# Rescheduling the hand-over from the gate phase to the value phase on VectorE and ScalarE: tail dots, rounding of the first expert values and weights, and the GELU of `hid`

A Trainium2 kernel in raw Bass, reviewed for correctness before it was run.

## The reference

~~~python
import math
import jax
import jax.numpy as jnp
from jax import lax
import numpy as np
D_MODEL = 1024
BATCH = 1
SEQ = 512
DEPTH = 1
DEC_BATCH = 8
DEC_SEQ = 4
PAST_LEN = 256
PAGE_SIZE = 128
HEAD_DIM = 64
N_HEADS_FOX = 8
N_HEADS_DIL = 8
W_FOX = N_HEADS_FOX * HEAD_DIM
W_DIL = N_HEADS_DIL * HEAD_DIM
D_MIX = W_FOX + W_DIL
N_IN = 3 * W_FOX + 3 * W_DIL + N_HEADS_FOX
DIL_CONFIGS = ((128, 1), (512, 4), (2048, 16))
MAX_WINDOW = 2048
Q_BLOCK = 128
N_BUCKETS = 32
MAX_DISTANCE = 2048
N_KEYS = 128
N_EXPERTS = N_KEYS * N_KEYS
PEER_HEADS = 8
PEER_TOPK = 16
D_QUERY = 256
PEER_BLOCK = 256
RMS_EPS = 1e-6
FORGET_BIAS_INIT = 3.0
kernel_name = "hymba_fox_dilated_peer_step"
def rmsnorm(x, g):
    x32 = x.astype(jnp.float32)
    y = x32 * lax.rsqrt(jnp.mean(x32 * x32, axis=-1, keepdims=True) + RMS_EPS)
    return (y * g.astype(jnp.float32)).astype(x.dtype)
def t5_bucket(dist):
    exact = N_BUCKETS // 2
    d32 = jnp.maximum(dist, 1).astype(jnp.float32)
    large = exact + (jnp.log(d32 / exact) / math.log(MAX_DISTANCE / exact) * (N_BUCKETS - exact)).astype(jnp.int32)
    return jnp.where(dist < exact, dist, jnp.minimum(large, N_BUCKETS - 1))
def dilation_bias(rel_bias, window, dil):
    span = window // dil
    dist = jnp.arange(span + 1, dtype=jnp.int32) * dil
    return rel_bias[t5_bucket(dist)].astype(jnp.float32)
def split_projection(xn, w_in, b_f):
    z = xn @ w_in
    lead = z.shape[:-1]
    cuts = [W_FOX, 2 * W_FOX, 3 * W_FOX, 3 * W_FOX + W_DIL, 3 * W_FOX + 2 * W_DIL, 3 * W_FOX + 3 * W_DIL]
    qa, ka, va, qb, kb, vb, fz = jnp.split(z, cuts, axis=-1)
    fox = lambda t: t.reshape(*lead, N_HEADS_FOX, HEAD_DIM)
    dil = lambda t: t.reshape(*lead, N_HEADS_DIL, HEAD_DIM)
    logf = jax.nn.log_sigmoid(fz.astype(jnp.float32) + b_f.astype(jnp.float32))
    return fox(qa), fox(ka), fox(va), dil(qb), dil(kb), dil(vb), logf
def fox_prompt(q, k, v, logf):
    b, s, h, dh = q.shape
    nb = s // Q_BLOCK
    scale = dh ** -0.5
    k32 = k.astype(jnp.float32)
    v32 = v.astype(jnp.float32)
    cum_t = jnp.cumsum(logf, axis=1).transpose(0, 2, 1)
    q_blocks = q.reshape(b, nb, Q_BLOCK, h, dh).transpose(1, 0, 2, 3, 4)
    c_blocks = cum_t.reshape(b, h, nb, Q_BLOCK).transpose(2, 0, 1, 3)
    k_pos = jnp.arange(s)
    def block(args):
        qi, ci, bi = args
        sc = jnp.einsum("bqhd,bkhd->bhqk", qi.astype(jnp.float32), k32) * scale
        sc = sc + ci[..., :, None] - cum_t[:, :, None, :]
        q_pos = bi * Q_BLOCK + jnp.arange(Q_BLOCK)
        sc = jnp.where(k_pos[None, :] <= q_pos[:, None], sc, -jnp.inf)
        p = jax.nn.softmax(sc, axis=-1)
        return jnp.einsum("bhqk,bkhd->bqhd", p, v32)
    o = lax.map(block, (q_blocks, c_blocks, jnp.arange(nb)))
    return o.transpose(1, 0, 2, 3, 4).reshape(b, s, h, dh)
def fox_sample(q, k_new, v_new, logf_new, k_past, v_past, logf_past):
    past = k_past.shape[1]
    n_new = q.shape[1]
    scale = q.shape[-1] ** -0.5
    q32 = q.astype(jnp.float32)
    cum = jnp.cumsum(jnp.concatenate([logf_past.astype(jnp.float32), logf_new], axis=1), axis=1).transpose(0, 2, 1)
    sc = jnp.concatenate([
        jnp.einsum("bqhd,bkhd->bhqk", q32, k_past.astype(jnp.float32)),
        jnp.einsum("bqhd,bkhd->bhqk", q32, k_new.astype(jnp.float32))], axis=-1) * scale
    sc = sc + cum[:, :, past:, None] - cum[:, :, None, :]
    q_pos = past + jnp.arange(n_new)
    k_pos = jnp.arange(past + n_new)
    sc = jnp.where(k_pos[None, :] <= q_pos[:, None], sc, -jnp.inf)
    p = jax.nn.softmax(sc, axis=-1)
    return (jnp.einsum("bhqk,bkhd->bqhd", p[..., :past], v_past.astype(jnp.float32))
            + jnp.einsum("bhqk,bkhd->bqhd", p[..., past:], v_new.astype(jnp.float32)))
def dilated_prompt_branch(q, k, v, bias, window, dil):
    b, s, h, dh = q.shape
    span = window // dil
    n = s // dil
    nb = -(-n // Q_BLOCK)
    n_pad = nb * Q_BLOCK
    def residue(t):
        return t.reshape(b, n, dil, h, dh).transpose(0, 2, 1, 3, 4)
    qr = jnp.pad(residue(q), ((0, 0), (0, 0), (0, n_pad - n), (0, 0), (0, 0)))
    qr = qr.reshape(b, dil, nb, Q_BLOCK, h, dh).astype(jnp.float32)
    def key_windows(t):
        tr = jnp.pad(residue(t), ((0, 0), (0, 0), (Q_BLOCK, n_pad - n), (0, 0), (0, 0)))
        tr = tr.reshape(b, dil, nb + 1, Q_BLOCK, h, dh)
        return jnp.concatenate([tr[:, :, :-1], tr[:, :, 1:]], axis=3).astype(jnp.float32)
    kw = key_windows(k)
    vw = key_windows(v)
    sc = jnp.einsum("brcqhd,brckhd->brchqk", qr, kw) * dh ** -0.5
    i = jnp.arange(Q_BLOCK)[:, None]
    j = jnp.arange(2 * Q_BLOCK)[None, :]
    dist = Q_BLOCK + i - j
    band = (dist >= 0) & (dist <= span)
    real = (jnp.arange(nb)[:, None, None] >= 1) | (j >= Q_BLOCK)[None]
    mask = band[None] & real
    sc = sc + bias[jnp.clip(dist, 0, span)].transpose(2, 0, 1)
    sc = jnp.where(mask[:, None], sc, -jnp.inf)
    m = jnp.max(sc, axis=-1, keepdims=True)
    p = jnp.exp(sc - m)
    den = jnp.sum(p, axis=-1)
    o = jnp.einsum("brchqk,brckhd->brcqhd", p / den[..., None], vw)
    lse = (m[..., 0] + jnp.log(den)).transpose(0, 1, 2, 4, 3)
    o = o.reshape(b, dil, n_pad, h, dh)[:, :, :n].transpose(0, 2, 1, 3, 4).reshape(b, s, h, dh)
    lse = lse.reshape(b, dil, n_pad, h)[:, :, :n].transpose(0, 2, 1, 3).reshape(b, s, h)
    return o, lse
def combine_dilations(outs, lses):
    w = jax.nn.softmax(jnp.stack(lses, axis=0), axis=0)
    return jnp.sum(w[..., None] * jnp.stack(outs, axis=0), axis=0)
def dilated_prompt(q, k, v, rel_bias):
    outs, lses = [], []
    for window, dil in DIL_CONFIGS:
        o, l = dilated_prompt_branch(q, k, v, dilation_bias(rel_bias, window, dil), window, dil)
        outs.append(o)
        lses.append(l)
    return combine_dilations(outs, lses)
def dilated_sample(q, k_ext, v_ext, n_buf, rel_bias):
    n_new = q.shape[1]
    dh = q.shape[-1]
    q32 = q.astype(jnp.float32)
    outs, lses = [], []
    for window, dil in DIL_CONFIGS:
        span = window // dil
        idx = n_buf + jnp.arange(n_new)[:, None] - jnp.arange(span + 1)[None, :] * dil
        valid = idx >= 0
        idx = jnp.maximum(idx, 0)
        kg = jnp.take(k_ext, idx, axis=1).astype(jnp.float32)
        vg = jnp.take(v_ext, idx, axis=1).astype(jnp.float32)
        sc = jnp.einsum("bqhd,bqjhd->bhqj", q32, kg) * dh ** -0.5
        sc = sc + dilation_bias(rel_bias, window, dil).T[:, None, :]
        sc = jnp.where(valid, sc, -jnp.inf)
        m = jnp.max(sc, axis=-1, keepdims=True)
        p = jnp.exp(sc - m)
        den = jnp.sum(p, axis=-1)
        outs.append(jnp.einsum("bhqj,bqjhd->bqhd", p / den[..., None], vg))
        lses.append((m[..., 0] + jnp.log(den)).transpose(0, 2, 1))
    return combine_dilations(outs, lses)
def merge_heads(o_fox, o_dil, g_fox, g_dil, w_out, dtype):
    lead = o_fox.shape[:-2]
    y = jnp.concatenate([rmsnorm(o_fox.reshape(*lead, W_FOX), g_fox),
                         rmsnorm(o_dil.reshape(*lead, W_DIL), g_dil)], axis=-1)
    return (y.astype(dtype) @ w_out).astype(dtype)
def peer(xn, w_query, sub_keys, u_tab, v_tab):
    lead = xn.shape[:-1]
    x2 = xn.reshape(-1, D_MODEL)
    t = x2.shape[0]
    nblk = -(-t // PEER_BLOCK)
    xb = jnp.pad(x2, ((0, nblk * PEER_BLOCK - t), (0, 0))).reshape(nblk, PEER_BLOCK, D_MODEL)
    half = D_QUERY // 2
    k1 = sub_keys[0].astype(jnp.float32)
    k2 = sub_keys[1].astype(jnp.float32)
    def block(xt):
        q = (xt @ w_query).astype(jnp.float32).reshape(PEER_BLOCK, PEER_HEADS, D_QUERY)
        s1 = jnp.einsum("thc,nc->thn", q[..., :half], k1)
        s2 = jnp.einsum("thc,nc->thn", q[..., half:], k2)
        v1, i1 = lax.top_k(s1, PEER_TOPK)
        v2, i2 = lax.top_k(s2, PEER_TOPK)
        cand = (v1[..., :, None] + v2[..., None, :]).reshape(PEER_BLOCK, PEER_HEADS, PEER_TOPK * PEER_TOPK)
        cidx = (i1[..., :, None] * N_KEYS + i2[..., None, :]).reshape(PEER_BLOCK, PEER_HEADS, PEER_TOPK * PEER_TOPK)
        top, pos = lax.top_k(cand, PEER_TOPK)
        eidx = jnp.take_along_axis(cidx, pos, axis=-1)
        g = jax.nn.softmax(top, axis=-1)
        hid = jnp.einsum("thkd,td->thk", u_tab[eidx].astype(jnp.float32), xt.astype(jnp.float32))
        a = g * jax.nn.gelu(hid, approximate=False)
        return jnp.einsum("thk,thkd->td", a, v_tab[eidx].astype(jnp.float32))
    out = lax.map(block, xb).reshape(nblk * PEER_BLOCK, D_MODEL)[:t]
    return out.reshape(*lead, D_MODEL).astype(xn.dtype)
def setup_inputs(seed: int = 0) -> dict:
    key = jax.random.key(seed)
    ks = jax.random.split(key, 24)
    f32 = jnp.float32
    n_pages = PAST_LEN // PAGE_SIZE
    n_used = DEC_BATCH * n_pages
    n_pool = n_used + max(1, n_used // 4)
    win_buf = min(MAX_WINDOW, PAST_LEN)
    def nrm(k, shape, scale):
        return jax.random.normal(k, shape, f32) * scale
    return {
        "x_prompt": nrm(ks[0], (BATCH, SEQ, D_MODEL), 1.0),
        "x_sample": nrm(ks[1], (DEC_BATCH, DEC_SEQ, D_MODEL), 1.0),
        "cache_k_fox": nrm(ks[2], (DEPTH, n_pool, PAGE_SIZE, N_HEADS_FOX, HEAD_DIM), 1.0),
        "cache_v_fox": nrm(ks[3], (DEPTH, n_pool, PAGE_SIZE, N_HEADS_FOX, HEAD_DIM), 1.0),
        "cache_logf_fox": jax.nn.log_sigmoid(FORGET_BIAS_INIT + nrm(ks[4], (DEPTH, n_pool, PAGE_SIZE, N_HEADS_FOX), 1.0)),
        "cache_k_win": nrm(ks[5], (DEPTH, DEC_BATCH, win_buf, N_HEADS_DIL, HEAD_DIM), 1.0),
        "cache_v_win": nrm(ks[6], (DEPTH, DEC_BATCH, win_buf, N_HEADS_DIL, HEAD_DIM), 1.0),
        "page_table": jax.random.permutation(ks[7], n_pool)[:n_used].reshape(DEC_BATCH, n_pages).astype(jnp.int32),
        "g_attn": 1.0 + nrm(ks[8], (DEPTH, D_MODEL), 0.02),
        "w_in": nrm(ks[9], (DEPTH, D_MODEL, N_IN), D_MODEL ** -0.5),
        "b_fgate": FORGET_BIAS_INIT + nrm(ks[10], (DEPTH, N_HEADS_FOX), 0.1),
        "g_out_fox": 1.0 + nrm(ks[11], (DEPTH, W_FOX), 0.02),
        "g_out_dil": 1.0 + nrm(ks[12], (DEPTH, W_DIL), 0.02),
        "w_out": nrm(ks[13], (DEPTH, D_MIX, D_MODEL), D_MIX ** -0.5),
        "rel_bias": nrm(ks[14], (N_BUCKETS, N_HEADS_DIL), 0.5),
        "g_ffn": 1.0 + nrm(ks[15], (DEPTH, D_MODEL), 0.02),
        "w_query": nrm(ks[16], (DEPTH, D_MODEL, PEER_HEADS * D_QUERY), D_MODEL ** -0.5),
        "sub_keys": nrm(ks[17], (DEPTH, 2, N_KEYS, D_QUERY // 2), (D_QUERY // 2) ** -0.5),
        "u_experts": nrm(ks[18], (DEPTH, N_EXPERTS, D_MODEL), D_MODEL ** -0.5),
        "v_experts": nrm(ks[19], (DEPTH, N_EXPERTS, D_MODEL), (PEER_HEADS * PEER_TOPK) ** -0.5),
        "g_final": 1.0 + nrm(ks[20], (D_MODEL,), 0.02),
    }
def reference(x_prompt, x_sample, cache_k_fox, cache_v_fox, cache_logf_fox, cache_k_win, cache_v_win,
              page_table, g_attn, w_in, b_fgate, g_out_fox, g_out_dil, w_out, rel_bias, g_ffn,
              w_query, sub_keys, u_experts, v_experts, g_final):
    hp = x_prompt
    hs = x_sample
    n_dec = x_sample.shape[0]
    win_prompt = min(MAX_WINDOW, x_prompt.shape[1])
    n_buf = cache_k_win.shape[2]
    kfp, vfp, lfp, kfs, vfs, lfs, kwp, vwp, kws, vws = [], [], [], [], [], [], [], [], [], []
    for l in range(DEPTH):
        qa, ka, va, qb, kb, vb, lf = split_projection(rmsnorm(hp, g_attn[l]), w_in[l], b_fgate[l])
        o_fox = fox_prompt(qa, ka, va, lf)
        o_dil = dilated_prompt(qb, kb, vb, rel_bias)
        hp = hp + merge_heads(o_fox, o_dil, g_out_fox[l], g_out_dil[l], w_out[l], hp.dtype)
        hp = hp + peer(rmsnorm(hp, g_ffn[l]), w_query[l], sub_keys[l], u_experts[l], v_experts[l])
        kfp.append(ka)
        vfp.append(va)
        lfp.append(lf)
        kwp.append(kb[:, -win_prompt:])
        vwp.append(vb[:, -win_prompt:])
        qa, ka, va, qb, kb, vb, lf = split_projection(rmsnorm(hs, g_attn[l]), w_in[l], b_fgate[l])
        k_past = cache_k_fox[l][page_table].reshape(n_dec, -1, N_HEADS_FOX, HEAD_DIM)
        v_past = cache_v_fox[l][page_table].reshape(n_dec, -1, N_HEADS_FOX, HEAD_DIM)
        lf_past = cache_logf_fox[l][page_table].reshape(n_dec, -1, N_HEADS_FOX)
        o_fox = fox_sample(qa, ka, va, lf, k_past, v_past, lf_past)
        o_dil = dilated_sample(qb, jnp.concatenate([cache_k_win[l], kb], axis=1),
                               jnp.concatenate([cache_v_win[l], vb], axis=1), n_buf, rel_bias)
        hs = hs + merge_heads(o_fox, o_dil, g_out_fox[l], g_out_dil[l], w_out[l], hs.dtype)
        hs = hs + peer(rmsnorm(hs, g_ffn[l]), w_query[l], sub_keys[l], u_experts[l], v_experts[l])
        kfs.append(ka)
        vfs.append(va)
        lfs.append(lf)
        kws.append(kb)
        vws.append(vb)
    y_prompt = rmsnorm(hp, g_final)
    y_sample = rmsnorm(hs, g_final)
    return (y_prompt, y_sample,
            jnp.stack(kfp), jnp.stack(vfp), jnp.stack(lfp),
            jnp.stack(kfs), jnp.stack(vfs), jnp.stack(lfs),
            jnp.stack(kwp), jnp.stack(vwp),
            jnp.stack(kws), jnp.stack(vws))
_drawn_inputs = setup_inputs
def setup_inputs(seed=0):
    import zlib
    import numpy as np
    out = dict(_drawn_inputs(seed))
    spreads = {}
    factors = {'g_out_fox': 16.925, 'g_out_dil': 17.678, 'g_ffn': 30.288, 'g_final': 8.715}
    for name, (base, spread) in spreads.items():
        noise = np.random.default_rng([zlib.crc32(name.encode()), seed]).standard_normal(out[name].shape)
        drawn = base * np.exp(spread * noise) if base else spread * noise
        out[name] = jnp.asarray(drawn.astype(out[name].dtype))
    for name, factor in factors.items():
        out[name] = (out[name] * factor).astype(out[name].dtype)
    return out
~~~

## The kernel before

This version passed the check below.

Parts that the change does not touch are left out, as marked.

~~~python
import math
import numpy as np
import concourse.bass as bass
from concourse import mybir
from contextlib import ExitStack
F32 = mybir.dt.float32
F32R = mybir.dt.float32r
U32 = mybir.dt.uint32
BF16 = mybir.dt.bfloat16
ACT = mybir.ActivationFunctionType
ALU = mybir.AluOpType
AX = mybir.AxisListType
P = 128
D = 1024
KD = D // P
SEQ, DEC_B, DEC_S, PAST = 512, 8, 4, 256
PAGE = 128
NS = DEC_B * DEC_S
NT = SEQ + NS
TT = SEQ // P + 1
NTP = TT * P
HALF = NT // 2
HD, NH = 64, 8
PAIRS = NH
NBK = 32
NEG = -1.0e30
EPS = 1e-6
NK = 128
TOPK = 16
DIST = SEQ + P
SCALE8 = HD ** 0.5
TD = SEQ - P
TDT = TD // P
CH = 32
NCH = TD // CH
GT = 4
NG = NK // GT
NSLOT = NH * TOPK
SG = P // NS
SR = NSLOT // SG
ROW = SG + 1
def rows(t):
    return P if t < TT - 1 else NS
def build(nc, A, O):
    ctx = ExitStack()
    persistent = ExitStack()
    def sem(name):
        return ctx.enter_context(nc.semaphore(name))
    def sb(stack, name, shape, dt=F32, side="left"):
        return stack.enter_context(nc.sbuf_tensor(name, shape, dt, side=side))
    def ps(stack, name, shape):
        return stack.enter_context(nc.psum_tensor(name, shape, F32))
    bias_dram = nc.dram_tensor("bias_rows", (2 * NH, DIST), F32, kind="Internal").ap()
    turned_dram = nc.dram_tensor("turned_bias_rows", (NH, DIST), F32, kind="Internal").ap()
    tile_dram = nc.dram_tensor("bias_tiles", (2, NH, P, SEQ), F32, kind="Internal").ap()
    cum_dram = nc.dram_tensor("cum_rows", (NH, SEQ), F32, kind="Internal").ap()
    logf_dram = nc.dram_tensor("logf_rows", (NH, NT), F32, kind="Internal").ap()
    gate_dram = nc.dram_tensor("gate_matrix", (NCH, P, NK, CH), F32, kind="Internal").ap()
    gelu_dram = nc.dram_tensor("hidden_values", (NK, P, TD), F32, kind="Internal").ap()
    with ctx:
# ... lines 61 to 73 left out
        def brief(name):
            brief_sems.append(nc.alloc_semaphore(name=name))
            return brief_sems[-1]
        def late_sem(name):
            late_sems.append(nc.alloc_semaphore(name=name))
# ... lines 79 to 81 left out
        NORM_SEMS = ("cleared", "squared", "meaned", "rooted", "inverted", "rowed", "turned", "split_hi", "split_lo", "chain")
        def pipelined_norm(sems, source, row_of, slot_tiles, gain, stat, root, rtmp, sq, tp, hi, lo):
            cleared, squared, meaned, rooted, inverted, rowed, turned, split_hi, split_lo, chain = sems
            GROUPS = ((0, 3), (3, TT))
            HALVES = 2 * TT
# ... lines 87 to 172 left out
        def token_rows_product(st, tag, xhi, xlo, w, wld, w_dram, w_tiles, evacuate, acc):
            CW = 256
# ... lines 175 to 504 left out
        NPG = PAST // PAGE
        GB = 4
        UC = PAST + NS
# ... lines 508 to 515 left out
        T = sb(paged, "T", [P, 4, UC])
# ... lines 517 to 533 left out
        with ExitStack() as st:
            QB = TT - 1
            at = [sum(SEQ - i * P for i in range(b)) for b in range(QB + 1)]
            ET = sb(st, "ET", [P, 2, at[QB]])
# ... lines 538 to 547 left out
            S = [ps(st, f"S{i}", [P, SEQ]) for i in range(4)]
            ST = [ps(st, f"ST{i}", [P, SEQ]) for i in range(2)]
            OT = ps(st, "OT", [P, SEQ])
            DN = ps(st, "DN", [P, SEQ])
# ... lines 552 to 556 left out
            FOX = PAIRS // 2
# ... lines 558 to 562 left out
            def attend_on_gpsimd(pool):
# ... lines 564 to 568 left out
                for b in range(DEC_B):
                    g, bi = b // GB, b % GB
                    for i in range(NPG):
                        page = pool.value_load(pt[0:1, b * NPG + i:b * NPG + i + 1], min_val=0, max_val=n_pool - 1)
                        pool.dma_start(kc[:, b, :, i * PAGE:(i + 1) * PAGE], A["k_pages"][page]).then_inc(kld[g], 16)
                        pool.dma_start(vc[:, b, i], A["v_pages"][page]).then_inc(vld[g], 16)
                        src = A["logf_pages"][page].unsqueeze(1).broadcast_to([NH, DEC_S, PAGE])
                        pool.dma_start(lg[NS * bi:NS * (bi + 1), g, i * PAGE:(i + 1) * PAGE], src).then_inc(sam["lg"], 16)
# ... lines 577 to 692 left out
            def attend_on_vector(dve):
                nc.vector.memset(ones[:], 1.0).then_inc(ones_set, 1)
                def maxima(j, i):
                    n = (i + 1) * P
                    for u in range(2):
# ... lines 698 to 701 left out
                        nc.vector.tensor_tensor_reduce(
                            out=S[i % 2 * 2 + u][:, :n], in0=S[i % 2 * 2 + u][:, :n], in1=bias, scale=-1.0, scalar=3.0e38,
                            op0=ALU.add, op1=ALU.min, accum_out=negm[:, j % 2, u, i:i + 1]).then_inc(max_done, 1)
                def diagonals(j):
                    if j >= FOX:
# ... lines 707 to 834 left out
        with ExitStack() as st:
# ... lines 836 to 842 left out
            L = sb(st, "sL", [P, 2, UC])
            E = sb(st, "sE", [P, 2, UC])
            ET = sb(st, "sET", [P, 2, NPG + 1, P])
# ... lines 846 to 849 left out
            S = [ps(st, f"sS{i}", [P, UC]) for i in range(2)]
            TP = [ps(st, f"sTP{i}", [P, NPG + 1, P]) for i in range(2)]
            OP = [ps(st, f"sOP{i}", [P, 512]) for i in range(2)]
            OS = [ps(st, f"sOS{i}", [NS, 512]) for i in range(2)]
# ... lines 854 to 876 left out
            def _(dve):
# ... lines 878 to 897 left out
                def logits(i):
# ... lines 899 to 903 left out
                    nc.vector.tensor_tensor_reduce(
                        out=L[:, i % 2], in0=S[i % 2][:], in1=T[:, i], scale=-1.0 / SCALE8, scalar=3.0e38,
                        op0=ALU.add, op1=ALU.min, accum_out=negm[:, i:i + 1]).then_inc(s["l"], 1)
                logits(0)
                for i in range(4):
# ... lines 909 to 947 left out
            def _(pe):
# ... lines 949 to 974 left out
                for i, (kind, g) in enumerate(units):
# ... lines 976 to 990 left out
                    for bi in range(GB):
                        b = GB * g + bi
                        pe.wait_ge((vld, vwin)[kind][g], 16 * GB * (NPG, 1)[kind])
                        for j in range(NPG):
                            last = nc.tensor.matmul(OP[i % 2][NS * bi:NS * (bi + 1), :], ET[:, i % 2, j, NS * bi:NS * (bi + 1)],
# ... lines 996 to 1010 left out
        LOOK = ROW + GT
# ... lines 1012 to 1023 left out
        UR = 4
# ... lines 1025 to 1034 left out
        GG = sb(pick, "GG", [P, TT, P])
# ... lines 1036 to 1045 left out
        with ExitStack() as st:
            CW = 256
            CHUNKS = D // CW
# ... lines 1049 to 1058 left out
            hi_done, lo_done, mm_done, half_out, out_done, gain_ld, m_mean, m_root, m_chain, m_inv, q_split = (
                late_sem("po_" + n) for n in ("hi", "lo", "mm", "half", "out", "gain", "m_mean", "m_root", "m_chain", "m_inv", "q_split"))
            f_sems = [late_sem("f_" + n) for n in NORM_SEMS]
            block = st.enter_context(nc.Block())
# ... lines 1063 to 1181 left out
            pool.wait_ge(u_hi, m + 1)
            nc.gpsimd.tensor_tensor(ulo[:, i], uw[:, r], uhi[:, i].bitcast(F32), ALU.subtract).then_inc(u_lo, 1)
        def hidden_product(pe, m, i, parts=(0, 1)):
            if 0 in parts:
                pe.wait_ge(u_lo, m + 3)
                pe.wait_ge(gelu_done, m + 1)
            for k in range(parts[0] * KD // 2, (parts[-1] + 1) * KD // 2):
                last = mm3(hp[i][:, :TD], uhi[:, i, k], ulo[:, i, k], x2hi[:, k, P:SEQ], x2lo[:, k, P:SEQ],
                           k == 0, k == KD - 1)
            if 1 in parts:
                last.then_inc(h_mm, 1)
        def store_hidden(sp, m, i):
            sp.wait_ge(gelu_done, m + 3)
            sp.dma_start(gelu_dram[m], ge[:, i]).then_inc(ge_stored[i], 16)
        def hidden_gelu(act, m, i, store=True):
            act.wait_ge(h_mm, m + 3)
            act.wait_ge(ge_stored[i], (m - i) * 8 + 16)
            nc.scalar.activation(ge[:, i], hp[i][:, :TD], ACT.Gelu).then_inc(gelu_done, 1)
            if not store:
                return
            act.wait_ge(gelu_done, m + 3)
            act.dma_start(gelu_dram[m], ge[:, i]).then_inc(ge_stored[i], 16)
        RT = 4
        QX, GX = 16, 8
        MIX = QX - 3
        NI = NCH // 2
        GTI = (NK - RT * NH - QX - GX) // NI
        G0 = RT * NH + QX
        assert G0 + GTI * NI + GX == NK and GTI % 2 == 0 and QX % 2 == 0 and GX % 2 == 0 and RT % 2 == 0
        table_prep = sem("table_prep")
        table_spread = sem("table_spread")
        TK = TT * TOPK
        far = ExitStack()
        gb = sb(far, "gathered", [P, ROW, D], side="right")
        buffers = [gb[:, b] for b in range(ROW)] + [vw[:, i] for i in range(GT)]
        gathered = [sem(f"gathered{b}") for b in range(LOOK)]
        FIRST_DOTS = ROW
        TURN_ROWS = (ROW, ROW - 1)
        PAIR_ROWS = sum(TURN_ROWS)
        IN_TURNS = ((NI // 2 - 1) * PAIR_ROWS + 2 * ROW) * ROW
        LAST_DOTS = SR * ROW - FIRST_DOTS - IN_TURNS
        TAIL = FIRST_DOTS + IN_TURNS
        assert PAIR_ROWS == LOOK and 0 < LAST_DOTS <= 3 * (GX - 3)
        names = ("tr", "trev", "cut", "oh", "dist", "first", "mm", "ev", "part", "x2p", "tab", "idx", "dot", "hrow", "act")
        gs = {n: sem("g_" + n) for n in names}
        u_table, v_table = A["u_rows"], A["v_experts"].rearrange("n p d -> (n p) d")
        def request(pool, n, pairs=0):
            row, b = divmod(n, ROW)
            if n == 0:
                pool.wait_ge(gs["tab"], 1)
            if n == SG:
                pool.wait_ge(gs["idx"], LOOK)
            if row and b == 0:
                pool.wait_ge(gs["idx"], row + 1 + PAIR_ROWS * pairs)
            if n >= LOOK:
                pool.wait_ge(gs["dot"], n - LOOK + 1 + PAIR_ROWS * ROW * pairs)
            fetch(pool, n % LOOK, row % LOOK, b)
        def fetch(pool, to, slot, b):
            settle(pool)
            nc.gpsimd.indirect_dma_start(buffers[to], None, u_table,
                                         bass.IndirectOffsetOnAxis(ap=idx_row[:, slot, b:b + 1], axis=0)).then_inc(gathered[to], 16)
        def last_fetch(pool, t):
            row, b = divmod(TAIL + t, ROW)
            if b == 0:
                pool.wait_ge(gs["idx"], row + 1)
            to = tail_buffer(t)
            users = [n for n in range(TAIL) if n % LOOK == to] + [TAIL + q for q in range(t % ROW, t, ROW)]
            pool.wait_ge(gs["dot"], users[-1] + 1)
            fetch(pool, to, row % LOOK, b)
        def tail_buffer(t):
            free = sorted(range(ROW), key=lambda c: max(n for n in range(TAIL) if n % LOOK == c))
            return free[t % ROW]
        def multiply(dve, to, b, out):
            nc.vector.tensor_tensor_reduce(out=buffers[to], in0=buffers[to], in1=x2p[:, b // SG], scale=1.0, scalar=0.0,
                                           op0=ALU.mult, op1=ALU.add, accum_out=out).then_inc(gs["dot"], 1)
        with ExitStack() as st:
            w = w_q
            whi, wlo = q_hi, q_lo
            qT = sb(st, "qT", [P, 2, NT])
            sc = sb(st, "sc", [P, 2, TT, NK])
            sc2 = sb(st, "sc2", [P, 2, TT, NK])
            V8 = sb(st, "V8", [P, 2, TT, TOPK])
            X8 = sb(st, "X8", [P, 2, TT, TOPK], U32)
            XF = sb(st, "XF", [P, 2, TOPK, TT], BF16)
            HK = TOPK // 2
            NC = HK * TOPK + HK
# ... lines 1268 to 1286 left out
            wld = w_q_loaded
            names = ("hi", "lo", "mm", "ev", "smm", "sev", "read", "topk", "exin", "ex", "sum", "chain", "clr")
            qs = {n: sem("q_" + n) for n in names}
            qs["c"] = keys_loaded
            def route_on_sync(sp):
                sp.dma_start(iota[:], A["iota"]).then_inc(qs["c"], 16)
                assert RT % UR == 0 and QX % UR == 0
                for g in range(1, SG):
                    sp.dma_start(x2r[NS * g:NS * (g + 1), 1], x2r[:NS, 1]).then_inc(x2r_spread, 16)
# ... lines 1296 to 1305 left out
                for g in range(SG):
                    cols = slice(g * SR, (g + 1) * SR)
                    sp.dma_start(spread_idx[NS * g:NS * (g + 1), :, 0], sample_idx[:, cols]).then_inc(table_spread, 16)
                sp.wait_ge(table_prep, 3)
                for g in range(SG):
                    cols = slice(g * SR, (g + 1) * SR)
                    sp.dma_start(spread_gate[NS * g:NS * (g + 1), :, 0], GG[:NS, TT - 1, cols]).then_inc(table_spread, 16)
                for e in range(MIX + UR, QX + UR):
# ... lines 1314 to 1339 left out
            def route_on_scalar(act):
# ... lines 1341 to 1346 left out
                def split(n, u, j):
                    act.wait_ge(wld[u], 16 * j + 16)
                    act.wait_ge(qs["mm"], n + 1)
                    nc.scalar.activation(whi[:, u], w[:, u], ACT.Copy).then_inc(qs["hi"], 1)
                def turn(j, last):
                    for u in range(2):
                        n = 2 * j + u
                        act.wait_ge(qs["mm"], n + 3)
                        act.wait_ge(qs["smm"], n + 1)
                        nc.scalar.activation(qT[:, u].rearrange("p (a b) -> p a b", a=2), zp[:, :, :HALF],
# ... lines 1357 to 1388 left out
            def route_on_tensor(pe):
# ... lines 1390 to 1392 left out
                with pe.Fori(0, NH) as j:
                    for u in range(2):
# ... lines 1395 to 1397 left out
                        for k in range(KD):
                            for f in range(2):
                                last = mm3(zp[:, f, :HALF], whi[:, u, k], wlo[:, u, k],
                                           x2hi[:, k, f * HALF:(f + 1) * HALF], x2lo[:, k, f * HALF:(f + 1) * HALF],
                                           k == 0, k == KD - 1)
                        last.then_inc(qs["mm"], 1)
                        hidden_product(pe, RT * j + u, u)
                        pe.wait_ge(qs["ev"], n + 2)
# ... lines 1406 to 1425 left out
            def route_on_vector(dve):
# ... lines 1427 to 1431 left out
                LINKS = 18
# ... lines 1433 to 1509 left out
                dve.wait_ge(table_prep, 2)
                nc.vector.tensor_copy(idx_row[:, :, 0:SG], eidx[:, 0:LOOK, 0:SG]).then_inc(gs["tab"], 1)
                dve.wait_ge(table_spread, 16 * SG)
                nc.vector.tensor_copy(eidx[:, 0:SR, SG:], spread_idx[:]).then_inc(gs["tab"], 1)
                dve.wait_ge(gs["tab"], 2)
                nc.vector.tensor_copy(idx_row[:, :, SG:], eidx[:, 0:LOOK, SG:]).then_inc(gs["idx"], LOOK)
                dve.wait_ge(qs["ex"], 1)
                nc.vector.tensor_reduce(sm[:], heads, axis=AX.X, op=ALU.add).then_inc(qs["sum"], 1)
# ... lines 1518 to 1526 left out
        RING, AHEAD = 4, 2
# ... lines 1528 to 1536 left out
        alo = sb(value, "alo", [P, GT, TD], F32R)
        acc_s = sb(value, "acc_s", [P, 2 * RING * 4 * P - 2 * GT * TD])
        vhi = sb(value, "vhi", [P, GT, D], F32R)
        vlo = sb(value, "vlo", [P, GT, D], F32R)
# ... lines 1541 to 1543 left out
        gt = [x.rearrange("p (c i t) -> p c i t", c=NCH, i=GT)
              for x in (early_gates[1][:].rearrange("p i t -> p (i t)"), late_gates[1])]
        vld = [sem(f"x_vld{i}") for i in range(GT)]
        row_landed = [sem(f"x_row{b}") for b in range(ROW)]
        gld = [sem(f"x_gld{i}") for i in range(2)]
        names = ("a", "ahi", "alo", "vhi", "vlo", "vmm", "clear", "idx", "crow", "s0", "s1", "fetched", "init")
        xs = {n: sem("x_" + n) for n in names}
        BR = 4
# ... lines 1552 to 1555 left out
        def fetch_v_row(pool, r, slot, b):
            if b == 0:
                pool.wait_ge(xs["idx"], r + 1)
            pool.wait_ge(xs["fetched"], r * ROW + b + 1)
            settle(pool)
            nc.gpsimd.indirect_dma_start(gb[:, b], None, v_table,
                                         bass.IndirectOffsetOnAxis(ap=idx_row[:, slot, b:b + 1], axis=0)).then_inc(row_landed[b], 16)
        def weigh(dve, c, par):
            nc.vector.tensor_tensor(hd[par][:, c].rearrange("p (c t) -> p c t", c=NCH),
                                    hd[par][:, c].rearrange("p (c t) -> p c t", c=NCH), gt[par][:, :, c], ALU.mult).then_inc(xs["a"], 1)
        def round_v(act, c):
            nc.scalar.activation(vhi[:, c], vw[:, c], ACT.Copy).then_inc(xs["vhi"], 1)
        def rest_of_v(dve, m, c):
            dve.wait_ge(xs["vhi"], m + 1)
            nc.vector.tensor_tensor(vlo[:, c], vw[:, c], vhi[:, c].bitcast(F32), ALU.subtract).then_inc(xs["vlo"], 1)
        def round_a(act, m, c, par):
            act.wait_ge(xs["a"], m + 1)
            nc.scalar.activation(ahi[:, c], hd[par][:, c], ACT.Copy).then_inc(xs["ahi"], 1)
        def rest_of_a(dve, m, c, par):
            dve.wait_ge(xs["ahi"], m + 1)
            nc.vector.tensor_tensor(alo[:, c], hd[par][:, c], ahi[:, c].bitcast(F32), ALU.subtract).then_inc(xs["alo"], 1)
        stored = [sem(f"g_stored{u}") for u in range(2)]
        GR = CH // 4
        groups = [(u, r) for u in range(2) for r in range(GR)]
        N2 = 2 * GR
        assert G0 % UR == 0 and GTI * 2 % UR == 0 and GX % UR == 0 and NI % 2 == 0
        def over_turns(eng, turn):
            with eng.Fori(0, NI // 2 - 1) as pair:
                turn(pair, 0, False)
                turn(pair, 1, False)
            turn(NI // 2 - 1, 0, True)
            turn(NI // 2 - 1, 1, True)
        def slot(half, i):
            return (GTI * half + i) % UR
        def interleave(half_tile, group):
            at = 0
            for i in range(GTI):
                for part in range(2):
                    half_tile(i, part)
                    upto = N2 * (2 * i + part + 1) // (2 * GTI)
                    while at < upto:
                        group(at)
                        at += 1
        def gate_on_tensor(pe):
            pe.sem_inc(gs["mm"], RING)
            def turn(pair, half, last):
                j = 2 * pair + half
                def group(i):
                    pe.wait_ge(gs["oh"], j * N2 + i + 1)
                    if i % 2:
                        pe.wait_ge(gs["first"], j * N2 // 2 + i // 2 + 1 + GR // 2)
                    pe.wait_ge(gs["ev"], j * N2 + i + 1)
                    for k in range(4):
                        last = nc.tensor.matmul(gp[i % 2][:, k], oh[:, i % RING, k], og[:, i % RING, k], start=True, stop=True)
                    last.then_inc(gs["mm"], 1)
                interleave(lambda i, part: hidden_product(pe, G0 + GTI * j + i, i % 2, (part,)), group)
            over_turns(pe, turn)
            for e in range(GX):
                hidden_product(pe, NK - GX + e, e % 2)
        def gate_on_gpsimd(pool):
            pool.wait_ge(gs["trev"], 3)
# ... lines 1617 to 1638 left out
            over_turns(pool, turn)
            for t in range(LAST_DOTS):
                last_fetch(pool, t)
            for b in range(ROW):
                fetch_v_row(pool, 0, 0, b)
        def gate_on_vector(dve):
            dve.sem_inc(gs["part"], 2)
            dve.sem_inc(gs["ev"], 2)
            def build_one_hots(j, i):
                u, r = groups[i]
                if r == 0:
                    dve.wait_ge(gs["cut"], 2 * j + u + 1)
                dve.wait_ge(gs["mm"], j * N2 + i + 1)
                for k in range(4):
                    col = lambda q: chunkT[:, u, q, 4 * r + k:4 * r + k + 1]
                    if i % 2 == 0:
                        nc.vector.tensor_scalar(oh[:, i % RING, k], iota[:], col(1), None, ALU.is_equal)
                    last = nc.vector.tensor_scalar(og[:, i % RING, k], iota[:], col(0), col(2), ALU.is_equal, ALU.mult)
                last.then_inc(gs["oh"], 1)
                if r == GR - 1:
                    dve.wait_ge(gs["oh"], j * N2 + i + 1)
                    dve.sem_inc(gs["part"], 1)
            def dot(n, out, pair=0):
                row, b = divmod(n, ROW)
                dve.wait_ge(gathered[n % LOOK], 16 * (n // LOOK + 1) + 16 * ROW * pair)
                multiply(dve, n % LOOK, b, out)
                if b == ROW - 1:
                    later = row + LOOK + PAIR_ROWS * pair
                    nc.vector.tensor_copy(idx_row[:, row % LOOK], eidx[:, bass.ds(later, 1)].rearrange("p a b -> p (a b)")).then_inc(gs["idx"], 1)
            def keep(pair, half, n):
                done = FIRST_DOTS // ROW + half * ROW
                dve.wait_ge(gs["dot"], (done + n + PAIR_ROWS * pair) * ROW)
                nc.vector.tensor_copy(hid[:, bass.ds(done + PAIR_ROWS * pair, n)], hrow[:, :n]).then_inc(gs["hrow"], 1)
                dve.wait_ge(gs["hrow"], 2 * pair + half + 1)
            def split_lo(m, i, r):
                dve.wait_ge(u_hi, m + 1)
                nc.vector.tensor_tensor(ulo[:, i], uw[:, r], uhi[:, i].bitcast(F32), ALU.subtract).then_inc(u_lo, 1)
            def turn(pair, half, last):
                j = 2 * pair + half
                rows_here = ROW if last else TURN_ROWS[half]
                at, built = 0, AHEAD
                for i in range(GTI):
                    while built < N2 * (i + 1) // GTI + AHEAD:
                        if built < N2:
                            build_one_hots(j, built)
                        elif not (last and half):
                            build_one_hots(j + 1, built - N2)
                        built += 1
                    split_lo(G0 + GTI * j + i + 2, i % 2, slot(half, i + 2))
                    while at < rows_here * ROW * (i + 1) // GTI:
                        q, b = divmod(at, ROW)
                        dot(FIRST_DOTS + half * ROW * ROW + at, hrow[:, q, b:b + 1], pair)
                        at += 1
                keep(pair, half, rows_here)
            dve.wait_ge(gs["x2p"], 2)
            dve.wait_ge(u_lo, G0 + 3)
            split_lo(G0 + 1, 1, 1)
            for i in range(AHEAD):
                build_one_hots(0, i)
            for n in range(FIRST_DOTS):
                dot(n, hid[:, n // ROW, n % ROW:n % ROW + 1])
            over_turns(dve, turn)
            for e in range(GX - 2):
                split_lo(NK - GX + e + 2, e % 2, (e + 2) % UR)
                for t in range(3 * e, min(3 * e + 3, LAST_DOTS)):
                    row, b = divmod(TAIL + t, ROW)
                    to = tail_buffer(t)
                    landings = len([n for n in range(TAIL) if n % LOOK == to]) + t // ROW + 1
                    dve.wait_ge(gathered[to], 16 * landings)
                    multiply(dve, to, b, hid[:, row, b:b + 1])
                if e == GX - 4:
                    dve.wait_ge(gs["dot"], SR * ROW)
                    nc.vector.tensor_copy(idx_row[:, 0:BR], eidx[:, 0:BR]).then_inc(xs["idx"], BR)
                    dve.sem_inc(xs["fetched"], ROW)
                    dve.wait_ge(stored[1], 16 * (NI + 1))
                    for c in range(GT):
                        rest_of_v(dve, c, c)
            dve.wait_ge(gs["act"], 1)
            nc.vector.tensor_tensor(coef[:], hid[:], sgate[:], ALU.mult)
            dve.wait_ge(gld[0], 32)
            for c in range(GT):
                weigh(dve, c, 0)
            for c in range(GT):
                rest_of_a(dve, c, c, 0)
        def gate_on_scalar(act):
            act.sem_inc(stored[0], 16)
            act.sem_inc(stored[1], 16)
            act.sem_inc(gs["first"], GR // 2)
            u_split_hi(act, G0 + 1, 1, 1)
            def first_one_hot(j, i):
                u, r = groups[i]
                act.wait_ge(gs["cut"], 2 * j + u + 1)
                act.wait_ge(gs["mm"], j * N2 + i + 1)
                for k in range(4):
                    last = nc.scalar.activation(oh[:, i % RING, k], iota[:], ACT.Abs, scale=-1.0,
                                                bias=chunkT[:, u, 1, 4 * r + k:4 * r + k + 1])
                last.then_inc(gs["dist"], 1)
                act.wait_ge(gs["dist"], j * (N2 // 2) + i // 2 + 1)
                nc.scalar.activation(oh[:, i % RING], oh[:, i % RING], ACT.Relu, scale=-1.0, bias=1.0).then_inc(gs["first"], 1)
            first_one_hot(0, 1)
            def turn(pair, half, last):
                j = 2 * pair + half
                def tile(i, part):
                    m = G0 + GTI * j + i
                    if part == 1:
                        hidden_gelu(act, m, i % 2, False)
                        u_split_hi(act, m + 2, i % 2, slot(half, i + 2))
                def store(j, u):
                    act.wait_ge(gs["ev"], j * N2 + (u + 1) * GR + 2)
                    act.dma_start(gate_dram[2 * j + u], gst[:, u]).then_inc(stored[u], 16)
                def group(i):
                    u, r = groups[i]
                    if r == 1 and u == 1:
                        store(j, 0)
                    if r == 0:
                        act.wait_ge(stored[u], 16 * j + 16)
                    act.wait_ge(gs["mm"], j * N2 + i + RING + 1)
                    nc.scalar.activation(gst[:, u, :, 4 * r:4 * r + 4].rearrange("p i t -> p t i"), gp[i % 2][:],
                                         ACT.Copy).then_inc(gs["ev"], 1)
                    if i % 2 and i + 2 < N2:
                        first_one_hot(j, i + 2)
                    elif i % 2 and not (last and half):
                        first_one_hot(j + 1, i + 2 - N2)
                interleave(tile, group)
                store(j, 1)
            over_turns(act, turn)
            for e in range(GX):
                hidden_gelu(act, NK - GX + e, e % 2)
                if e < GX - 2:
                    u_split_hi(act, NK - GX + e + 2, e % 2, (e + 2) % UR)
                if 1 <= e <= GT:
                    act.wait_ge(stored[0], 16 * (NI + 1))
                    act.wait_ge(vld[e - 1], 16)
                    round_v(act, e - 1)
                if e == GX - 3:
                    act.wait_ge(gs["dot"], SR * ROW)
                    act.wait_ge(gs["hrow"], NI)
                    nc.scalar.activation(hid[:], hid[:], ACT.Gelu).then_inc(gs["act"], 1)
                if e == GX - 2:
                    act.wait_ge(gs["mm"], NI * N2 + RING)
                    for c in range(GT):
                        round_a(act, c, c, 0)
        def gate_on_sync(sp):
            def turn(pair, half, last):
                j = 2 * pair + half
                for i in range(GTI):
                    u_fetch(sp, G0 + GTI * j + i + UR, slot(half, i))
                    if i:
                        store_hidden(sp, G0 + GTI * j + i - 1, (i - 1) % 2)
                store_hidden(sp, G0 + GTI * j + GTI - 1, (GTI - 1) % 2)
            over_turns(sp, turn)
            for e in range(UR, GX):
                u_fetch(sp, NK - GX + e, e % UR)
                if e == UR + 1:
                    sp.wait_ge(gs["dot"], TAIL)
                    for i in range(GT):
                        sp.dma_start(vw[:, i], A["v_experts"][i]).then_inc(vld[i], 16)
            for u in range(2):
                sp.wait_ge(stored[u], 16 * (NI + 1))
            for i in range(2):
                sp.wait_ge(ge_stored[i], 8 * 2 * GT + 16)
            sp.wait_ge(gs["cut"], 2 * NI)
            load_gates(sp, 0, 0)
            for i in range(GT):
                sp.wait_ge(xs["vlo"], i + 1)
                sp.dma_start(vw[:, i], A["v_experts"][GT + i]).then_inc(vld[i], 16)
            sp.wait_ge(u_lo, NK + 2)
            load_gates(sp, 1, 1)
        gate.close()
        hidden.close()
        with ExitStack() as st:
            va = {t: ps(st, f"va{t}", [P, 2, SEQ]) for t in (1, 0, 2)}
            acc0 = ps(st, "acc0", [P, D])
            BT = 16
            NB = NK // BT
            assert BR * NB == SR
            def over_bodies(eng, step):
                step(0, True, False)
                with eng.Fori(0, NB - 2) as j:
                    step(j + 1, False, False)
                step(NB - 1, False, True)
            ns = {n: sem("n_" + n) for n in ("ld", "set", "tile", "sample", "first", "sum", "sq", "mean", "root", "inv", "y", "chain", "out", "gain", "y0")}
            ssq, root, rtmp = (sb(st, "f" + n, [P, TT]) for n in ("ssq", "root", "rtmp"))
            gf = sb(st, "fgain", [P, D])
            sq = sb(st, "fsq", [P, D])
            steps = ((0, TT - 2), (TT - 2, TT - 1), (TT - 1, TT))
            def sum_samples(pe):
                pe.wait_ge(x2r_spread, 16 * SG)
                pe.wait_ge(ns["first"], 1)
                pe.wait_ge(xs["s1"], SR + 1)
                for f in range(2):
                    ins = nc.tensor.matmul(acc0[:NS, f * SEQ:(f + 1) * SEQ], slot_sum[:], acc_s[:, f * SEQ:(f + 1) * SEQ], start=True, stop=True)
# ... lines 1831 to 1864 left out
            def final_on_scalar(act):
# ... lines 1866 to 1870 left out
                def square_root(g):
                    a, b = steps[g]
                    act.wait_ge(ns["mean"], g + 1)
                    nc.scalar.activation(root[:, a:b], ssq[:, a:b], ACT.Sqrt).then_inc(ns["root"], 1)
                act.wait_ge(xs["s0"], SR * SG + 1)
                nc.scalar.activation(h[:, 0], acc0[:], ACT.Copy).then_inc(ns["first"], 1)
                act.wait_ge(ns["set"], 1)
# ... lines 1878 to 1897 left out
            def value_on_sync(sp):
                def body(b, first, last):
                    for q in range(BT // GT):
# ... lines 1901 to 1904 left out
                        if not (first and q < 2):
                            for i in range(GT):
                                sp.wait_ge(xs["vlo"], (g - 1) * GT + i + 1)
                                sp.dma_start(vw[:, i], A["v_experts"][g * GT + i]).then_inc(vld[i], 16)
                for i in range(2):
                    sp.wait_ge(ge_stored[i], 8 * NK + 16)
                sp.dma_start(gf[:], A["g_final"].broadcast_to([P, D])).then_inc(ns["ld"], 16)
                over_bodies(sp, body)
            def value_on_scalar(act):
                act.wait_ge(gs["dot"], SR * ROW)
                nc.scalar.activation(acc0[:], h[:, 0], ACT.Copy).then_inc(xs["init"], 1)
                def body(b, first, last):
                    for i in range(BT):
                        m = b * BT + i
                        c = i % GT
                        if first and i < GT:
                            continue
                        act.wait_ge(vld[c], 4 * (m - c) + 16)
                        act.wait_ge(xs["vmm"], m - GT + 1)
                        round_v(act, c)
                        round_a(act, m, c, i // GT % 2)
                over_bodies(act, body)
            def value_on_vector(dve):
# ... lines 1928 to 1932 left out
                def add_expert(b, n):
                    q, c = divmod(n, ROW)
                    r = b * BR + q
                    dve.wait_ge(row_landed[c], 16 * r + 16)
                    if c < SG:
# ... lines 1938 to 1940 left out
                        dve.wait_ge(xs["s0"], r * SG + c + 2)
                        dve.sem_inc(xs["fetched"], 1)
                    else:
                        nc.vector.scalar_tensor_tensor(acc_s[:], gb[:, c], crow[:, q, c:c + 1], acc_s[:],
                                                       ALU.mult, ALU.add).then_inc(xs["s1"], 1)
                        dve.wait_ge(xs["s1"], r + 2)
                        dve.sem_inc(xs["fetched"], 1)
                        nc.vector.tensor_copy(idx_row[:, q:q + 1], eidx[:, bass.ds(r + BR, 1)]).then_inc(xs["idx"], 1)
                def body(b, first, last):
                    nc.vector.tensor_copy(crow[:], coef[:, bass.ds(b * BR, BR)]).then_inc(xs["crow"], 1)
                    dve.wait_ge(xs["crow"], b + 1)
                    at = 0
# ... lines 1953 to 1968 left out
            def value_on_gpsimd(pool):
                pool.wait_ge(gs["mm"], NI * N2 + RING)
                nc.gpsimd.memset(acc_s[:], 0.0).then_inc(xs["clear"], 1)
                def body(b, first, last):
# ... lines 1973 to 1980 left out
            def value_on_tensor(pe):
                def body(b, first, last):
                    for i in range(BT):
# ... lines 1984 to 1988 left out
                        for t in range(TDT):
                            cols = slice(t * P, (t + 1) * P)
                            if start and t == 0:
                                pe.wait_ge(gs["ev"], NI * N2 + 2)
                            if start and t == 1:
                                pe.wait_ge(gelu_done, NK + 2)
                            if start and t == 2:
                                pe.wait_ge(gs["dot"], SR * ROW)
                            for f in range(2):
                                out = va[t][:, f]
# ... lines 1999 to 2069 left out
def kernel(**inputs):
# ... lines 2071 to 2076 left out
    F = NH * HD
# ... lines 2078 to 2086 left out
    arrays = {
# ... lines 2088 to 2102 left out
        "slot_sum": np.tile(np.eye(NS, dtype=np.float32), (SG, 1)),
# ... lines 2104 to 2107 left out
        "iota": np.tile(np.arange(P, dtype=np.float32), (P, 1)),
# ... lines 2109 to 2115 left out
    A = {k[3:]: nc.dram_tensor(k, a.shape, mybir.dt.from_np(a.dtype), kind="ExternalInput").ap() for k, a in arrays.items()}
    O = {k: nc.dram_tensor("out_" + k, shape, F32, kind="ExternalOutput").ap() for k, shape in outs.items()}
# ... lines 2118 to 2127 left out
~~~

## The change

The last eight hidden tiles overlap with the remaining dot products and with preparation of the first four value experts. The change spreads the 15 tail dots over six VectorE steps with the table `TAIL_DOTS`, fewer early and more late, so the hidden splits are not held up by gathers. The value work that used to sit inside that loop moves behind it. Weighting, the residue of v and the residue of a are then done expert by expert, so TensorE can start on expert 0 sooner, and the GELU of `hid` moves to just before the last expert.

~~~diff
--- before.py
+++ after.py
@@ -1220,8 +1220,10 @@
         PAIR_ROWS = sum(TURN_ROWS)
         IN_TURNS = ((NI // 2 - 1) * PAIR_ROWS + 2 * ROW) * ROW
         LAST_DOTS = SR * ROW - FIRST_DOTS - IN_TURNS
         TAIL = FIRST_DOTS + IN_TURNS
+        TAIL_DOTS = (3, 4, 5, 7, 10, 15)
+        assert TAIL_DOTS[-1] == LAST_DOTS and len(TAIL_DOTS) == GX - 2
         assert PAIR_ROWS == LOOK and 0 < LAST_DOTS <= 3 * (GX - 3)
         names = ("tr", "trev", "cut", "oh", "dist", "first", "mm", "ev", "part", "x2p", "tab", "idx", "dot", "hrow", "act")
         gs = {n: sem("g_" + n) for n in names}
         u_table, v_table = A["u_rows"], A["v_experts"].rearrange("n p d -> (n p) d")
@@ -1697,29 +1699,30 @@
                 build_one_hots(0, i)
             for n in range(FIRST_DOTS):
                 dot(n, hid[:, n // ROW, n % ROW:n % ROW + 1])
             over_turns(dve, turn)
+            done = 0
             for e in range(GX - 2):
                 split_lo(NK - GX + e + 2, e % 2, (e + 2) % UR)
-                for t in range(3 * e, min(3 * e + 3, LAST_DOTS)):
+                upto = TAIL_DOTS[e]
+                for t in range(done, upto):
                     row, b = divmod(TAIL + t, ROW)
                     to = tail_buffer(t)
                     landings = len([n for n in range(TAIL) if n % LOOK == to]) + t // ROW + 1
                     dve.wait_ge(gathered[to], 16 * landings)
                     multiply(dve, to, b, hid[:, row, b:b + 1])
-                if e == GX - 4:
-                    dve.wait_ge(gs["dot"], SR * ROW)
-                    nc.vector.tensor_copy(idx_row[:, 0:BR], eidx[:, 0:BR]).then_inc(xs["idx"], BR)
-                    dve.sem_inc(xs["fetched"], ROW)
-                    dve.wait_ge(stored[1], 16 * (NI + 1))
-                    for c in range(GT):
-                        rest_of_v(dve, c, c)
-            dve.wait_ge(gs["act"], 1)
-            nc.vector.tensor_tensor(coef[:], hid[:], sgate[:], ALU.mult)
+                done = upto
+            dve.wait_ge(gs["dot"], SR * ROW)
+            nc.vector.tensor_copy(idx_row[:, 0:BR], eidx[:, 0:BR]).then_inc(xs["idx"], BR)
+            dve.sem_inc(xs["fetched"], ROW)
+            dve.wait_ge(stored[1], 16 * (NI + 1))
             dve.wait_ge(gld[0], 32)
             for c in range(GT):
+                if c == GT - 1:
+                    dve.wait_ge(gs["act"], 1)
+                    nc.vector.tensor_tensor(coef[:], hid[:], sgate[:], ALU.mult)
                 weigh(dve, c, 0)
-            for c in range(GT):
+                rest_of_v(dve, c, c)
                 rest_of_a(dve, c, c, 0)
         def gate_on_scalar(act):
             act.sem_inc(stored[0], 16)
             act.sem_inc(stored[1], 16)
@@ -1765,20 +1768,19 @@
             for e in range(GX):
                 hidden_gelu(act, NK - GX + e, e % 2)
                 if e < GX - 2:
                     u_split_hi(act, NK - GX + e + 2, e % 2, (e + 2) % UR)
-                if 1 <= e <= GT:
+                if 3 <= e < 3 + GT:
                     act.wait_ge(stored[0], 16 * (NI + 1))
-                    act.wait_ge(vld[e - 1], 16)
-                    round_v(act, e - 1)
-                if e == GX - 3:
-                    act.wait_ge(gs["dot"], SR * ROW)
-                    act.wait_ge(gs["hrow"], NI)
-                    nc.scalar.activation(hid[:], hid[:], ACT.Gelu).then_inc(gs["act"], 1)
-                if e == GX - 2:
-                    act.wait_ge(gs["mm"], NI * N2 + RING)
-                    for c in range(GT):
-                        round_a(act, c, c, 0)
+                    act.wait_ge(vld[e - 3], 16)
+                    round_v(act, e - 3)
+            act.wait_ge(gs["mm"], NI * N2 + RING)
+            for c in range(GT - 1):
+                round_a(act, c, c, 0)
+            act.wait_ge(gs["dot"], SR * ROW)
+            act.wait_ge(gs["hrow"], NI)
+            nc.scalar.activation(hid[:], hid[:], ACT.Gelu).then_inc(gs["act"], 1)
+            round_a(act, GT - 1, GT - 1, 0)
         def gate_on_sync(sp):
             def turn(pair, half, last):
                 j = 2 * pair + half
                 for i in range(GTI):
~~~

## The check

The check is the build for the chip, then a run in the instruction-level simulator with its race detector on. The run must end, and the outputs must be finite and agree with the reference within bounds. The ways it can end:

A. it passes
B. a data race: two accesses to the same memory (SBUF, PSUM or DRAM) that nothing orders, a PSUM bank conflict among them
C. a semaphore race: a wait that different increments can meet, or an increment or clear that is not ordered with a wait and can change what the wait sees
D. deadlock or hang: instructions wait on each other for ever, whether the build finds the cycle, the simulator stops, or the run times out
E. NaN or inf turns up in an output or on the way
F. wrong values: finite, but they differ from the reference by more than the check allows
G. a read of memory that was never written or still holds another tile's data, or an access out of bounds
H. the build refuses the kernel: no space, an operand or instruction that the hardware rules do not allow, or a check of the builder such as low-precision accumulation
I. the chip stops the program with an error

## The review, before the run

**Constants.** NI=6, GTI=12, G0=48, N2=16, RING=4, SR=32, ROW=5, LOOK=9. IN_TURNS=(2·9+10)·5=140, so TAIL=145 and LAST_DOTS=15. `TAIL_DOTS` ends in 15 and has GX-2=6 entries, so both new assertions hold.

**Deadlock between VectorE and ScalarE (highest risk).**
- In the loop, `split_lo(122+e)` needs `u_hi` from ScalarE step e. ScalarE step e needs `h_mm` for tile 120+e, which needs the split of that tile, made two steps earlier. The chain moves forward only.
- ScalarE step 3 now waits for `vld[0]`. SyncE issues that load after `gs["dot"] >= TAIL`, which VectorE reaches before its tail loop. `u_fetch(126)` and `u_fetch(127)` follow those issues and need only early splits.
- VectorE blocks on the value work only after `split_lo(127)`, so TensorE can finish tile 127 and ScalarE can leave its loop.
- For c=0..2, `weigh` raises `a`, ScalarE's `round_a` raises `ahi`, and `rest_of_a` waits for it. For c=3, VectorE waits for `gs["act"]`. ScalarE raises it after `round_a(2)`, which needs only a>=3. `round_a(3)` comes after the GELU and needs a>=4 from `weigh(3)`. There is no cycle.
- `gld[0] >= 32` comes from `load_gates(sp, 0, 0)`, which SyncE issues before its first `vlo` wait. The reverse order would have hung.

**Tail gathers.** Dot order is unchanged and only the split points 3,4,5,7,10,15 differ. `last_fetch(t)` for t>=5 waits for dot TAIL+t-5, an earlier dot. `landings` does not depend on e.

**Shared SBUF.**
- The sizes and waits indicate that `vhi` and `vlo` reuse the two halves of `gst`. ScalarE still waits `stored[0] >= 112` and VectorE still waits `stored[1] >= 112`; both counts end at 16+6·16=112.
- `ahi`, `alo` and `acc_s` match the size of `oh` plus `og`. `round_a` follows `gs["mm"] >= 100`, and `alo` follows `ahi`.
- `vw[:, i]` is reloaded after `vlo >= i+1`. That follows both readers of the slot, since `rest_of_v` waits for `vhi`.
- `idx_row` and `gb` are reused only after `gs["dot"] >= 160`, so all gathers have landed and been read. `fetched` rises after the same wait.

**Orderings formerly implied.**
- `alo >= 1` used to imply all four `vlo`; now it implies only `vlo >= 1`. Expert 0 needs only that, because `rest_of_v(c)` precedes `rest_of_a(c)`.
- `vlo >= 4`, which precedes the second gate load and the `gf` load, now comes after more work than before, so reuse there is ordered more strongly.

**PSUM.** TensorE may start m=0 earlier. Its own first-use waits remain: `ev >= 98`, `gelu_done >= 130` and `gs["dot"] >= 160`. ScalarE's copy into `acc0` also waits for all dots. The PSUM page requires engines to be kept apart by bank and quadrant, and these waits still do so.

**Same-engine hazards.** The vector-engine page warns that program order alone does not make a read after write safe. `rest_of_a(c)` reads `hd` after `ahi >= c+1`, which implies `weigh(c)` completed. `coef` has no increment of its own. It precedes `weigh(3)`, whose completion returns through `ahi >= 4` before `crow` is copied. The old code relied on the same chain.

**`hid`.** ScalarE waits for dot 160 and `hrow >= 6` (six turns, one `keep` each). `coef` waits for `act`.

**Names and numerics.** `done` inside `keep` is its own local. Arithmetic and rounding are unchanged, and ScalarE steps 3..6 cover exactly four `round_v`.

**Least trusted place.** The c=3 exchange around `gs["act"]`, together with TensorE's earlier start on m=0, whose operand waits are partly in omitted lines. Those lines must already wait for `alo`, since `vlo` came long before it in the old order.

Chances: A 93%, B 2.5%, C 1%, D 1.5%, E 0.3%, F 1%, G 0.4%, H 0.2%, I 0.1%.

Forecast: A.

## The result

The version passed the check. It also gave the right result on a Trainium2 chip.

## An earlier try

An earlier version of this change failed with a data race:

~~~text
RaceCondition: Single-core race (core 0)
READ(coef) without proper synchronization with prior op WRITE(coef) which is DVE instruction #2226, but this READ is only synchronized with DVE instructions through #2223.
Prior Instruction I-13176 : DVE TensorTensor wait:S[g_act]>=1 out=[dt.float32@coef_set:[[160, 128], [1, 160]]] in=[dt.float32@hid_set:[[160, 128], [1, 160]], dt.float32@sgate_set:[[160, 128], [1, 160]]] op=AluOpType.mult 
Current Instruction I-13182 : DVE TensorCopy out=[dt.float32@crow_set:[[20, 128], [1, 20]]] in=[dt.float32@coef_set:[[160, 128], [1, 20]]]  update:S[x_crow]++1
~~~

From that version to this one:

~~~diff
--- before.py
+++ after.py
@@ -1711,23 +1711,24 @@
                     dve.wait_ge(gathered[to], 16 * landings)
                     multiply(dve, to, b, hid[:, row, b:b + 1])
                 done = upto
             dve.wait_ge(gs["dot"], SR * ROW)
             nc.vector.tensor_copy(idx_row[:, 0:BR], eidx[:, 0:BR]).then_inc(xs["idx"], BR)
             dve.sem_inc(xs["fetched"], ROW)
             dve.wait_ge(stored[1], 16 * (NI + 1))
             dve.wait_ge(gld[0], 32)
             for c in range(GT):
+                if c == GT - 1:
+                    dve.wait_ge(gs["act"], 1)
+                    nc.vector.tensor_tensor(coef[:], hid[:], sgate[:], ALU.mult)
                 weigh(dve, c, 0)
                 rest_of_v(dve, c, c)
                 rest_of_a(dve, c, c, 0)
-            dve.wait_ge(gs["act"], 1)
-            nc.vector.tensor_tensor(coef[:], hid[:], sgate[:], ALU.mult)
         def gate_on_scalar(act):
             act.sem_inc(stored[0], 16)
             act.sem_inc(stored[1], 16)
             act.sem_inc(gs["first"], GR // 2)
             u_split_hi(act, G0 + 1, 1, 1)
             def first_one_hot(j, i):
                 u, r = groups[i]
                 act.wait_ge(gs["cut"], 2 * j + u + 1)
                 act.wait_ge(gs["mm"], j * N2 + i + 1)
@@ -1767,23 +1768,24 @@
             for e in range(GX):
                 hidden_gelu(act, NK - GX + e, e % 2)
                 if e < GX - 2:
                     u_split_hi(act, NK - GX + e + 2, e % 2, (e + 2) % UR)
                 if 3 <= e < 3 + GT:
                     act.wait_ge(stored[0], 16 * (NI + 1))
                     act.wait_ge(vld[e - 3], 16)
                     round_v(act, e - 3)
             act.wait_ge(gs["mm"], NI * N2 + RING)
-            for c in range(GT):
+            for c in range(GT - 1):
                 round_a(act, c, c, 0)
             act.wait_ge(gs["dot"], SR * ROW)
             act.wait_ge(gs["hrow"], NI)
             nc.scalar.activation(hid[:], hid[:], ACT.Gelu).then_inc(gs["act"], 1)
+            round_a(act, GT - 1, GT - 1, 0)
         def gate_on_sync(sp):
             def turn(pair, half, last):
                 j = 2 * pair + half
                 for i in range(GTI):
                     u_fetch(sp, G0 + GTI * j + i + UR, slot(half, i))
                     if i:
                         store_hidden(sp, G0 + GTI * j + i - 1, (i - 1) % 2)
                 store_hidden(sp, G0 + GTI * j + GTI - 1, (GTI - 1) % 2)
             over_turns(sp, turn)
~~~

## Which parts matter

Each of these was run through the same check:

- the change without its part at lines 1709 to 1721 (from `if e == GX - 4:`) of the kernel before: failed with a data race ("RaceCondition: Single-core race (core 0) / READ(gathered) without proper synchronization with prior op WRITE(gathered) which is DVE instruction #2178, but this READ is only synchronized with DVE instructions through #2176. / Prior Instruction I-13111 : DVE TENSOR_TENSOR_REDUCE wait:S[gathered1]>=272 out=[dt.float32@gathered_set+1024:[[5120, 128], [1, 1024]], dt.float32@hid_set+145:[[160, 128], [1, 1]]] in=[dt.float32@gathered_set+1024:[[5120, 128], [1, 1024]], dt.float32@x2p_set:[[2048, 128], [1, 1024]], 0, 1] isa_opcode=174 verify=True op_name=TENSOR_TE")
- the change without its part at lines 1769 to 1780 (from `if 1 <= e <= GT:`) of the kernel before: passed the check

## Why

The version passed, and its result on the chip was right. The riskiest places were the `coef` read, the `gs["act"]` exchange, the split loop bounds and the moved wait on all dots.

**`coef` and its first reader.** VectorE writes `coef[:]` with an instruction that has no increment. VectorE reads it later in `nc.vector.tensor_copy(crow[:], coef[:, bass.ds(b * BR, BR)])`.

What orders the two is a trip through ScalarE. `coef` is written before `weigh(dve, 3, 0)`, which raises `xs["a"]` to 4. `round_a` for c=3 waits for that and raises `xs["ahi"]`, and `rest_of_a` waits for `ahi >= 4` before VectorE reaches `crow`.

The earlier try decides this point. It wrote `coef` after the loop, as the fourth instruction counted from `weigh(3)`: `weigh(3)`, `rest_of_v(3)`, `rest_of_a(3)`, `coef`. The tool names `coef` as #2226 and says the read is synchronized "only synchronized with DVE instructions through #2223". Counting back three gives `weigh(3)`, exactly what `ahi >= 4` vouches for. Moving `coef` in front of `weigh(3)` puts it inside that chain.

**The `gs["act"]` exchange.** In VectorE's order, the wait for `act` comes before `weigh(3)`. In ScalarE's order, `for c in range(GT - 1):` comes first, then the GELU that raises `act`, then `round_a(act, GT - 1, GT - 1, 0)`. Of `xs["a"]`, ScalarE therefore needs no more than 3 to reach the GELU, and `weigh(0)` to `weigh(2)` supply it.

With the earlier try's ScalarE order and this VectorE order, `round_a(3)` would wait for `a >= 4` ahead of the GELU, while VectorE waits for `act` ahead of `weigh(3)`. That would be a deadlock (not run).

The old ScalarE part also passed with the new VectorE part. It puts the GELU at e=5 and the four `round_a` at e=6, which has no such cycle. So the new ScalarE schedule is not needed to pass the check. Whether it is faster is not shown.

**Each tail dot runs once.** `done = upto` makes the six steps cover t=0..2, 3, 4, 5..6, 7..9 and 10..14. The dots total 5+140+15=160.

The run without lines 1709 to 1721 also loses `done = upto`, since that line stands in the replaced block. By the code, e=1 then starts again at t=0. The named write goes to `hid_set+145`, which is t=0, and to buffer 1, whose wait is 16·(16+1)=272. A second multiply with the same wait would read bytes that the first wrote in place, with nothing new between them. The reading instruction is cut off in the message, so this match is inferred. That run tests the loop bound more than the move.

**The move of the value block.** With `done = upto` kept and the block left at `if e == GX - 4:`, only 10 tail dots precede `dve.wait_ge(gs["dot"], SR * ROW)`. The other five stand later in VectorE's own queue, so it would wait for itself at 155 (not run).

**Not settled.** TensorE's operand waits for the first experts and some buffer aliases lie in omitted lines. The pass covers them; the printed code does not explain them. Other splits in `TAIL_DOTS` were not run.

## On a chip

The chip run gave the right result, so what stays open is speed and how much timing margin one run shows; nothing printed here measures either. The Trainium skill's page "VectorE: DVE Perf Modes" reports that a read after write between two consecutive VectorE instructions with no semaphore was measured to return stale data in the cases tried, and that a semaphore or one intervening VectorE instruction removed it. Whether the earlier try would have read stale `coef` on a chip is not shown, since the lines between the write and the read are partly omitted.

## The review in hindsight

The forecast was right. The deciding step was the same-engine check: "It precedes `weigh(3)`, whose completion returns through `ahi >= 4` before `crow` is copied." That is the chain whose absence broke the earlier try.

The deadlock check was also sound. It found that `round_a(2)` needs only `a >= 3` and that `round_a(3)` stands after the GELU, so the two engines cannot hold each other there. It named this c=3 exchange as the place of least trust, and the earlier try had failed over the `coef` write that now stands in that exchange.

Two limits remain. The wait of TensorE on `alo` was argued from the old order, since its lines are omitted; the pass is consistent with it. The review treated the split points as harmless without saying that 10 dots at e=4 made moving the old wait for all 160 necessary, though it did count the new order correctly.

## What to carry to other kernels

When an instruction without an increment is moved, find which later semaphore vouched for its completion, and check whether it still stands ahead of the instruction that raises that semaphore and whether its reader still comes after a wait that depends on it. Here a move of a few lines past `weigh(3)` on the same engine was enough for a race. When a loop's fixed bounds become a running start and end, check that the start advances, and that a wait on the full count in the same engine's queue stands after the last instruction there that raises it.
